# Rescheduled weight-split buffers in the shared key, value and query phases, with moved waits and steps in attention, the sample merge and the final norm

A Trainium2 kernel in raw Bass, reviewed for correctness before it was run.

## The reference

~~~python
import jax, jax.numpy as jnp
from jax import lax
import numpy as np
D_MODEL = 1024
BATCH = 1
SEQ = 1024
DEPTH = 2
DEC_BATCH = 8
DEC_SEQ = 8
PAST_LEN = 1024
PAGE_SIZE = 128
HEAD_DIM = 64
A_HEADS = 16
A_KV_HEADS = 4
A_GROUP = A_HEADS // A_KV_HEADS
A_WINDOW = 128
A_Q_W = A_HEADS * HEAD_DIM
A_KV_W = A_KV_HEADS * HEAD_DIM
A_QKV_WIDTH = A_Q_W + 2 * A_KV_W
B_SLOTS = 8
B_PATTERNS = ((128, 1), (512, 4), (2048, 16))
B_N_GROUPS = len(B_PATTERNS)
B_HEADS = B_N_GROUPS * B_SLOTS
B_MAX_WINDOW = max(w for w, _ in B_PATTERNS)
D_FF = -(-8 * D_MODEL // (3 * 256)) * 256
N_A_LAYERS = DEPTH // 2
N_B_LAYERS = DEPTH - N_A_LAYERS
BLOCK = 128
EPS = 1e-6
NEG = -1e30
kernel_name = 'yoco_swa_sink_dilated_decode_step'
def rms_norm(x, g):
    xf = x.astype(jnp.float32)
    y = xf * lax.rsqrt(jnp.mean(xf * xf, axis=-1, keepdims=True) + EPS)
    return y.astype(x.dtype) * g
def alibi_slopes(n):
    return jnp.asarray(2.0 ** (-8.0 * (np.arange(n) + 1) / n), dtype=jnp.float32)
def swiglu(x, w_gu, w_dn):
    gate, up = jnp.split(x @ w_gu, 2, axis=-1)
    return (jax.nn.silu(gate) * up) @ w_dn
def qkv_a(h, w_qkv):
    n, t = h.shape[:2]
    q, k, v = jnp.split(h @ w_qkv, [A_Q_W, A_Q_W + A_KV_W], axis=-1)
    return (q.reshape(n, t, A_KV_HEADS, A_GROUP, HEAD_DIM),
            k.reshape(n, t, A_KV_HEADS, HEAD_DIM),
            v.reshape(n, t, A_KV_HEADS, HEAD_DIM))
def shared_kv(x, g_kv, w_kv_s):
    n, t = x.shape[:2]
    k, v = jnp.split(rms_norm(x, g_kv) @ w_kv_s, 2, axis=-1)
    return k.reshape(n, t, B_SLOTS, HEAD_DIM), v.reshape(n, t, B_SLOTS, HEAD_DIM)
def banded_attention(q, k, v, slopes, dist_unit, max_dist, sinks=None):
    n, L, kh, g, d = q.shape
    nb = -(-L // BLOCK)
    pad = nb * BLOCK - L
    q = jnp.pad(q, ((0, 0), (0, pad), (0, 0), (0, 0), (0, 0)))
    k = jnp.pad(k, ((0, 0), (BLOCK, pad), (0, 0), (0, 0)))
    v = jnp.pad(v, ((0, 0), (BLOCK, pad), (0, 0), (0, 0)))
    qb = q.reshape(n, nb, BLOCK, kh, g, d)
    kb = k.reshape(n, nb + 1, BLOCK, kh, d)
    vb = v.reshape(n, nb + 1, BLOCK, kh, d)
    kc = jnp.concatenate([kb[:, :-1], kb[:, 1:]], axis=2)
    vc = jnp.concatenate([vb[:, :-1], vb[:, 1:]], axis=2)
    s = jnp.einsum('nbqhgd,nbkhd->nbhgqk', qb, kc).astype(jnp.float32) * HEAD_DIM ** -0.5
    qi = jnp.arange(BLOCK)[:, None]
    kj = jnp.arange(2 * BLOCK)[None, :]
    dist = BLOCK + qi - kj
    kpos = jnp.arange(nb)[:, None, None] * BLOCK + kj[None] - BLOCK
    valid = (dist >= 0) & (dist <= max_dist) & (kpos >= 0)
    s = s - slopes[None, None, :, :, None, None] * (dist_unit * dist).astype(jnp.float32)
    s = jnp.where(valid[None, :, None, None], s, NEG)
    lse = jax.nn.logsumexp(s, axis=-1)
    if sinks is not None:
        lse = jnp.logaddexp(lse, sinks.astype(jnp.float32)[None, None, :, :, None])
    p = jnp.exp(s - lse[..., None])
    o = jnp.einsum('nbhgqk,nbkhd->nbqhgd', p.astype(v.dtype), vc)
    o = o.reshape(n, nb * BLOCK, kh, g, d)[:, :L]
    lse = jnp.moveaxis(lse, -1, 2).reshape(n, nb * BLOCK, kh, g)[:, :L]
    return o, lse
def window_attention_sample(q, kc, vc, slopes, sinks):
    S = q.shape[1]
    W = kc.shape[1] - S
    s = jnp.einsum('bqhgd,bkhd->bhgqk', q, kc).astype(jnp.float32) * HEAD_DIM ** -0.5
    dist = (W + jnp.arange(S))[:, None] - jnp.arange(W + S)[None, :]
    valid = (dist >= 0) & (dist < A_WINDOW)
    s = s - slopes[None, :, :, None, None] * dist.astype(jnp.float32)
    s = jnp.where(valid, s, NEG)
    lse = jnp.logaddexp(jax.nn.logsumexp(s, axis=-1), sinks.astype(jnp.float32)[None, :, :, None])
    p = jnp.exp(s - lse[..., None])
    return jnp.einsum('bhgqk,bkhd->bqhgd', p.astype(vc.dtype), vc)
def to_sub(x, r):
    n, t = x.shape[:2]
    rest = x.shape[2:]
    x = jnp.swapaxes(x.reshape((n, t // r, r) + rest), 1, 2)
    return x.reshape((n * r, t // r) + rest)
def from_sub(x, n, r):
    L = x.shape[1]
    rest = x.shape[2:]
    x = jnp.swapaxes(x.reshape((n, r, L) + rest), 1, 2)
    return x.reshape((n, L * r) + rest)
def combine_groups(outs, lses):
    wts = jax.nn.softmax(jnp.stack(lses, axis=0), axis=0)
    return jnp.einsum('gnts,gntsd->ntsd', wts.astype(outs[0].dtype), jnp.stack(outs, axis=0))
def dilated_prompt(q, k, v, slopes):
    n = q.shape[0]
    outs, lses = [], []
    for gi, (w, r) in enumerate(B_PATTERNS):
        qs = to_sub(q[:, :, gi], r)[:, :, :, None]
        o, lse = banded_attention(qs, to_sub(k, r), to_sub(v, r), slopes[gi][:, None], r, w // r)
        outs.append(from_sub(o[:, :, :, 0], n, r))
        lses.append(from_sub(lse[..., 0], n, r))
    return combine_groups(outs, lses)
def dilated_sample(q, kc, vc, slopes):
    S = q.shape[1]
    W = kc.shape[1] - S
    outs, lses = [], []
    for gi, (w, r) in enumerate(B_PATTERNS):
        steps = jnp.arange(w // r + 1)
        idx = W + jnp.arange(S)[:, None] - r * steps[None, :]
        valid = idx >= 0
        idx = jnp.maximum(idx, 0)
        kg = kc[:, idx]
        vg = vc[:, idx]
        s = jnp.einsum('bshd,bskhd->bhsk', q[:, :, gi], kg).astype(jnp.float32) * HEAD_DIM ** -0.5
        s = s - slopes[gi][None, :, None, None] * (r * steps).astype(jnp.float32)
        s = jnp.where(valid[None, None], s, NEG)
        lse = jax.nn.logsumexp(s, axis=-1)
        p = jnp.exp(s - lse[..., None])
        outs.append(jnp.einsum('bhsk,bskhd->bshd', p.astype(vc.dtype), vg))
        lses.append(jnp.swapaxes(lse, 1, 2))
    return combine_groups(outs, lses)
def setup_inputs(seed: int = 0) -> dict:
    key = jax.random.key(seed)
    ks = jax.random.split(key, 18)
    wa = min(A_WINDOW, PAST_LEN)
    wb = min(B_MAX_WINDOW, PAST_LEN)
    def nrm(k, shape, scale=1.0):
        return scale * jax.random.normal(k, shape, jnp.float32)
    return {
        'x_prompt': nrm(ks[0], (BATCH, SEQ, D_MODEL)),
        'x_sample': nrm(ks[1], (DEC_BATCH, DEC_SEQ, D_MODEL)),
        'cache_a_k': nrm(ks[2], (N_A_LAYERS, DEC_BATCH, wa, A_KV_HEADS, HEAD_DIM)),
        'cache_a_v': nrm(ks[3], (N_A_LAYERS, DEC_BATCH, wa, A_KV_HEADS, HEAD_DIM)),
        'cache_b_k': nrm(ks[4], (DEC_BATCH, wb, B_SLOTS, HEAD_DIM)),
        'cache_b_v': nrm(ks[5], (DEC_BATCH, wb, B_SLOTS, HEAD_DIM)),
        'g_attn': 1.0 + nrm(ks[6], (DEPTH, D_MODEL), 0.05),
        'g_ffn': 1.0 + nrm(ks[7], (DEPTH, D_MODEL), 0.05),
        'w_qkv_a': nrm(ks[8], (N_A_LAYERS, D_MODEL, A_QKV_WIDTH), D_MODEL ** -0.5),
        'sinks_a': nrm(ks[9], (N_A_LAYERS, A_HEADS), 0.5),
        'w_o_a': nrm(ks[10], (N_A_LAYERS, A_Q_W, D_MODEL), A_Q_W ** -0.5),
        'g_kv': 1.0 + nrm(ks[11], (D_MODEL,), 0.05),
        'w_kv_s': nrm(ks[12], (D_MODEL, 2 * B_SLOTS * HEAD_DIM), D_MODEL ** -0.5),
        'w_q_b': nrm(ks[13], (N_B_LAYERS, D_MODEL, B_HEADS * HEAD_DIM), D_MODEL ** -0.5),
        'w_o_b': nrm(ks[14], (N_B_LAYERS, B_SLOTS * HEAD_DIM, D_MODEL), (B_SLOTS * HEAD_DIM) ** -0.5),
        'w_gate_up': nrm(ks[15], (DEPTH, D_MODEL, 2 * D_FF), D_MODEL ** -0.5),
        'w_down': nrm(ks[16], (DEPTH, D_FF, D_MODEL), D_FF ** -0.5),
        'g_final': 1.0 + nrm(ks[17], (D_MODEL,), 0.05),
    }
def reference(x_prompt, x_sample, cache_a_k, cache_a_v, cache_b_k, cache_b_v,
              g_attn, g_ffn, w_qkv_a, sinks_a, w_o_a, g_kv, w_kv_s, w_q_b, w_o_b,
              w_gate_up, w_down, g_final):
    slopes_a = alibi_slopes(A_HEADS).reshape(A_KV_HEADS, A_GROUP)
    slopes_b = alibi_slopes(B_HEADS).reshape(B_N_GROUPS, B_SLOTS)
    wa_p = min(A_WINDOW, x_prompt.shape[1])
    wb_p = min(B_MAX_WINDOW, x_prompt.shape[1])
    wa = cache_a_k.shape[2]
    wb = cache_b_k.shape[1]
    xp, xs = x_prompt, x_sample
    bp, tp = xp.shape[:2]
    bs, ts = xs.shape[:2]
    a_k_p, a_v_p, a_k_s, a_v_s = [], [], [], []
    for l in range(DEPTH):
        if l < N_A_LAYERS:
            hp = rms_norm(xp, g_attn[l])
            hs = rms_norm(xs, g_attn[l])
            qp, kp, vp = qkv_a(hp, w_qkv_a[l])
            qs, ks_, vs_ = qkv_a(hs, w_qkv_a[l])
            sink = sinks_a[l].reshape(A_KV_HEADS, A_GROUP)
            op, _ = banded_attention(qp, kp, vp, slopes_a, 1, A_WINDOW - 1, sink)
            kcs = jnp.concatenate([cache_a_k[l], ks_], axis=1)
            vcs = jnp.concatenate([cache_a_v[l], vs_], axis=1)
            osm = window_attention_sample(qs, kcs, vcs, slopes_a, sink)
            xp = xp + op.reshape(bp, tp, A_Q_W) @ w_o_a[l]
            xs = xs + osm.reshape(bs, ts, A_Q_W) @ w_o_a[l]
            a_k_p.append(kp[:, -wa_p:])
            a_v_p.append(vp[:, -wa_p:])
            a_k_s.append(kcs[:, -wa:])
            a_v_s.append(vcs[:, -wa:])
        else:
            if l == N_A_LAYERS:
                kbp, vbp = shared_kv(xp, g_kv, w_kv_s)
                kbs, vbs = shared_kv(xs, g_kv, w_kv_s)
                kcb = jnp.concatenate([cache_b_k, kbs], axis=1)
                vcb = jnp.concatenate([cache_b_v, vbs], axis=1)
            b = l - N_A_LAYERS
            hp = rms_norm(xp, g_attn[l])
            hs = rms_norm(xs, g_attn[l])
            qp = (hp @ w_q_b[b]).reshape(bp, tp, B_N_GROUPS, B_SLOTS, HEAD_DIM)
            qs = (hs @ w_q_b[b]).reshape(bs, ts, B_N_GROUPS, B_SLOTS, HEAD_DIM)
            op = dilated_prompt(qp, kbp, vbp, slopes_b)
            osm = dilated_sample(qs, kcb, vcb, slopes_b)
            xp = xp + op.reshape(bp, tp, B_SLOTS * HEAD_DIM) @ w_o_b[b]
            xs = xs + osm.reshape(bs, ts, B_SLOTS * HEAD_DIM) @ w_o_b[b]
        xp = xp + swiglu(rms_norm(xp, g_ffn[l]), w_gate_up[l], w_down[l])
        xs = xs + swiglu(rms_norm(xs, g_ffn[l]), w_gate_up[l], w_down[l])
    y_prompt = rms_norm(xp, g_final)
    y_sample = rms_norm(xs, g_final)
    return (y_prompt, y_sample,
            jnp.stack(a_k_p, axis=0), jnp.stack(a_v_p, axis=0), kbp[:, -wb_p:], vbp[:, -wb_p:],
            jnp.stack(a_k_s, axis=0), jnp.stack(a_v_s, axis=0), kcb[:, -wb:], vcb[:, -wb:])
_drawn_inputs = setup_inputs
def setup_inputs(seed=0):
    import zlib
    import numpy as np
    out = dict(_drawn_inputs(seed))
    spreads = {}
    factors = {}
    for name, (base, spread) in spreads.items():
        noise = np.random.default_rng([zlib.crc32(name.encode()), seed]).standard_normal(out[name].shape)
        drawn = base * np.exp(spread * noise) if base else spread * noise
        out[name] = __import__('jax').numpy.asarray(drawn.astype(out[name].dtype))
    for name, factor in factors.items():
        out[name] = (out[name] * factor).astype(out[name].dtype)
    return out
~~~

## The kernel before

This version passed the check below.

Parts that the change does not touch are left out, as marked.

~~~python
import numpy as np
import concourse.bass as bass
from concourse import mybir
from concourse.alu_op_type import AluOpType as ALU
F32 = mybir.dt.float32
F32R = mybir.dt.float32r
ACT = mybir.ActivationFunctionType
P = 128
DM = 1024
SEQ = 1024
NEWB, NEWT = 8, 8
NEW = NEWB * NEWT
TOK = SEQ + NEW
KT = DM // P
HD = 64
A_HEADS, A_KV, A_GRP = 16, 4, 4
B_SLOTS = 8
PATTERNS = ((128, 1), (512, 4), (2048, 16))
NG = len(PATTERNS)
DFF = -(-8 * DM // (3 * 256)) * 256
FT = DFF // P
PAST = 1024
EPS = 1e-6
NEG = -1e30
SCALE = HD ** -0.5
UNSCALE = 1.0 / SCALE
CH = ((0, 384), (384, 384), (768, TOK - 768))
MT = -(-TOK // P)
FCH = (FT,)
HALF = TOK // 2
CHK = HALF // 2
HP = KT // 2
PAIRS = FT // 2
CK = (3, 4, 4)
QP = KT // 2
NB = FT + QP * len(CK)
E7 = 7
UROW = B_SLOTS * HD + 2 * B_SLOTS
KEPT = 768
R16, R4, R1 = 512, 512, 128
SCOLS = R16 + R4 + R1 + NG * NEW
# ... lines 42 to 63 left out
PLAN = Plan()
NI, NROWS = E7 * NB, 2 * NB
ORDER = ("B11", "B21", "T2", "T3", "T1", "B22", "T4")
# ... lines 67 to 81 left out
OPERANDS = operand_blocks()
OPERAND_AT = {(c, e, k): i for i, (c, e, k, h) in enumerate(OPERANDS)}
NOP = len(OPERANDS)
PIECE_HOME = {}
# ... lines 86 to 99 left out
OPERANDS_IN = {(21, 3): range(0, 3), (21, 4): range(3, 6), (21, 5): range(6, 9), (21, 6): range(9, 12),
# ... lines 101 to 107 left out
PIECES_LO = (
# ... lines 109 to 112 left out
PIECES_HI = (
# ... lines 114 to 117 left out
PIECES_GAINED = (
    ["T30", "T10", "T31", "T11", "T32", "T12", "T33", "T13"],
    ["T10", "T30", "T11", "T31", "T12", "T32", "T13", "T33"])
PIECES_SUM = (
# ... lines 122 to 133 left out
def program(nc, t):
    from contextlib import ExitStack
    ctx = ExitStack()
    with ctx:
# ... lines 138 to 145 left out
        XT = at("XT", [P, KT * TOK], take(KT * W4))
        o_xh, o_xl = take(KT * W4 + 256), take(KT * W4 + 256)
        XH = at("XH", [P, KT * TOK + 64], o_xh, F32R)
        XL = at("XL", [P, KT * TOK + 64], o_xl, F32R)
        o_raw, o_wh, o_wl = take(8192), take(8192), take(8192)
        RAW = at("RAW", [P, 2, KT * P], o_raw)
        WH = at("WH", [P, 2, KT * P], o_wh, F32R)
        WL = at("WL", [P, 2, KT * P], o_wl, F32R)
        IDN = at("IDN", [P, P], take(512))
        ONES = at("ONES", [P, P], take(512))
        GAIN = at("GAIN", [P, 6 * KT], take(4 * 6 * KT))
        SINK = at("SINK", [P, 16], take(64))
        NSINK = at("NSINK", [P, 16], take(64))
        SINKS = at("SINKS", [P, 2], take(8))
        STD = at("STD", [P, 12], take(64))
        RST = at("RST", [P, 12], take(64))
        EPSB = at("EPSB", [P, 1], take(4))
        SM = at("SM", [P, 96], take(384))
        R = base[0]
# ... lines 165 to 167 left out
        SLH = [at(f"SLH{q}", [P, HP * P], o_slots[q], F32R) for q in range(4)]
        SLL = [at(f"SLL{q}", [P, HP * P], o_slots[q] + 4 * HP * P, F32R) for q in range(4)]
        ROWS = [at(f"ROW{r}", [P, KT * P], o) for r, o in enumerate((o_raw, o_raw + 4096, R + 69632, R + 52224))]
        XS = at("XS", [P, HP * P], R + 73728)
        o_xt = 16512
        o_hid = [R + 60928] + [o_xt + 2 * W4 * s for s in (3, 0, 1, 2)]
        GS = [at(f"GS{q}", [P, TOK], o_hid[q]) for q in range(5)]
        US = [at(f"US{q}", [P, TOK], o_hid[q] + W4) for q in range(5)]
# ... lines 176 to 181 left out
        HOMES = [("X", i) for i in range(16)] + [("R", i) for i in range(12)] + [("S", i) for i in range(2)]
        BH = {h: at(f"BH_{h[0]}{h[1]}", [P, HALF], home_parts(h)[0], F32R) for h in HOMES}
        BL = {h: at(f"BL_{h[0]}{h[1]}", [P, HALF], home_parts(h)[1], F32R) for h in HOMES}
        BF = {h: at(f"BF_{h[0]}{h[1]}", [P, HALF], home_parts(h)[1]) for h in HOMES}
        TH = {f"{name}{kk}": BH[h] for (name, kk), h in PIECE_HOME.items()}
        TL = {f"{name}{kk}": BL[h] for (name, kk), h in PIECE_HOME.items()}
        TF = {f"{name}{kk}": BF[h] for (name, kk), h in PIECE_HOME.items()}
        PLAINS = [dict(TF), dict(TF)]
# ... lines 190 to 193 left out
        UB = [at(f"UB{i}", [P, HALF], R + 56576 + H4 * i) for i in range(2)]
        SQ = at("SQ", [P, 2, TOK], R + 60928)
        RB, RBF = at("RB", [P, TOK], R + 71680), at("RBF", [P, TOK], R + 56576)
        SQS = at("SQS", [P, MT * P], R + 76032)
# ... lines 198 to 202 left out
        QA = at("QA", [P, 2, SEQ], R)
        KA = at("KA", [P, 2 * TOK], R + 8192)
        VA = at("VA", [P, MT, 256], R + 16896)
        TABA = at("TABA", [P, 16, 256], R + 26112)
        QNA = at("QNA", [P, 8, NEW], R + 42496)
        QNS = at("QNS", [P, 2, NEWB, 32], R + 44544)
        SA = at("SA", [P, 6, 2, 260], R + 46592)
        PA = [at("PA0", [P, 2, 512], R + 59072), at("PA1", [P, 2, 512], R)]
        SB = at("SB", [P, 3, 1024], o_wh)
        PT = at("PT", [P, 2, 512], o_wh + 12288)
        WHV = at("WHV", [P, 2, KT * P], R + 42496, F32R)
        WLV = at("WLV", [P, 2, KT * P], R + 50688, F32R)
        KCA = at("KCA", [P, NEWB, 2, P], R + 26112)
        VCA = at("VCA", [P, NEWB, 256], R + 63168)
        PSA = at("PSA", [P, NEWB, 192], R + 46592)
        PTA = at("PTA", [P, NEWB, P], R + 59072)
        PTN = at("PTN", [P, NEWB, P], R + 34304)
        TSA = at("TSA", [P, P + 120], R + 76032)
        QB = at("QB", [P, 12 * TOK], R)
        QBR = at("QBR", [P, 12 * TOK], R, F32R)
        KB = at("KB", [P, 4 * SEQ], R + 52224)
        KNB = at("KNB", [P, 4, NEW], R + 68608)
        VNB = at("VNB", [P, 512], R + 69632)
        VST = at("VST", [P, MT, 512], R)
        WH2 = at("WH2", [P, 2, KT * P], R + 18432, F32R)
        WL2 = at("WL2", [P, 2, KT * P], R + 26624, F32R)
        VG = [at("VG0", [P, 8, 512], o_xh), at("VG1", [P, 8, 512], o_xh + 16384)]
        KP = [at("KP4", [P, 4 * SEQ], o_xl), at("KP16", [P, 4 * SEQ], o_xl + 16384)]
        TAB = [at("TAB1", [P, 8, 256], o_raw), at("TAB4", [P, 8, 256], R + 71680), at("TAB16", [P, 8, P], o_raw)]
        ST = at("ST", [P, NG, 8, 16], o_xh + 32768)
        CM = at("CM", [P, 2, 8, 16], R + 71680)
        CW = at("CW", [P, NG, 8, 8], R + 72704)
        CS = at("CS", [P, NG, 8, 8], R + 73472)
        CB = at("CB", [P, 2, 512], o_xh + 28672)
        CT = [at("CT0", [P, 8, 8], R + 74240), at("CT1", [P, 8, 8], R + 74496)]
        TSB = at("TSB", [P, R16 + R4 + R1], R + 74752)
        KEY_HOMES, VALUE_HOMES = (R + 52224, o_xl), (o_xh + 16384, o_xh, o_wh + 4096)
        KC = [at(f"KC{b}", [P, 4, KEPT], KEY_HOMES[b % 2]) for b in range(NEWB)]
        VC = [at(f"VC{b}", [P, 6, 512], VALUE_HOMES[b % 3]) for b in range(NEWB)]
        SQN = [at("SQN0", [P, NG, 4, 32], o_xl + 32768), at("SQN1", [P, NG, 4, 32], o_xl + 12288)]
        TSW = at("TSW", [P, NG, 120], o_xl + 13824)
        OS = at("OS", [P, P], o_xl + 15264)
        PSB = at("PSB", [P, 2, SCOLS], o_xl + 16384)
        PTS = at("PTS", [P, 7, P], o_xl + 27136)
        PS = ctx.enter_context(nc.psum_tensor("PS", [P, 8, 512], F32))
# ... lines 248 to 256 left out
        S = {n: ctx.enter_context(nc.semaphore("s_" + n)) for n in names}
        xin = [ctx.enter_context(nc.semaphore(f"s_xin{k}")) for k in range(KT)]
        block = ctx.enter_context(nc.Block())
        ds = bass.ds
        hid = [nc.dram_tensor(f"hid{l}", (PAIRS, E7, P, HALF), F32, kind="Internal").ap() for l in range(2)]
        xsp = [nc.dram_tensor(f"xsp{l}", (KT, P, TOK), F32, kind="Internal").ap() for l in range(2)]
        def bank_parts(j):
            return ((PS[:, 3 * j:3 * j + 2, 0:384], 0, 768), (PS[:, 3 * j + 2:3 * j + 3, 0:CH[2][1]], 768, CH[2][1]))
        def like(ap, j_cols):
            return ap.rearrange("p (c n) -> p c n", c=2 if j_cols == 768 else 1)
        def loop(eng, lo, hi, body):
            if hi - lo == 1:
                body(lo)
            elif hi > lo:
                with eng.Fori(lo, hi, 1) as i:
                    body(i)
        def groups_done(eng, name):
            for j in range(2):
                eng.wait_ge(S[f"free{j}"], PLAN.groups[name] + PLAN.count[name] // 2)
        def keys_of(b):
            w = t["bk_in"]
# ... lines 278 to 297 left out
        CALLS = calls_b()
        C1, C2, C3 = 15, 27, len(CALLS)
        T_LAG, V_LAG = 2, 3
# ... lines 301 to 322 left out
        STEPS = 32
        TR_LAG, PV_LAG_A = 2, 3
# ... lines 325 to 329 left out
            return max(p - 1, 0) if p >= STEPS - 5 else p
        def bank_a(V):
            return 2 if V % 2 and V // 2 >= STEPS - 6 else 5
        def split_at(s, at):
            return 2 + s // 4 if s % 4 == at and s < STEPS else None
        OUT_AT = {25: (0, 1), 26: (2, 3), 27: (4,), 28: (5,), 31: (6,), 34: (7,)}
        def v_bank(which, m):
            return (6, 7, 0, 1, 2, 3, 4, 5)[(m + MT * (which == 2)) % 8]
        def v_phase(eng, s, which, dst, is_act):
            for m in range(0 if is_act else 1, MT, 2):
                if m == MT - 1:
                    eng.wait_ge(S["slab"], s + 2)
                else:
                    eng.wait_ge(S["vps"], (MT - 1) * which + m + 1)
# ... lines 344 to 366 left out
        ACC = (0, 6, 2, 4)
        ROW_BANKS = (6, 7, 0)
# ... lines 369 to 379 left out
        NORMED = {0: 0, 2: 1}
        def raw_count(s, j):
            return (s - j) // 2 + 1 if isinstance(s, int) else (s - j + 2) // 2
        PLAN_S = [0, 4, 4, 8, 8]
        PLAN_R = [0, 4, 7, 11, 14]
        @block.sync
        def _(sp):
            def slab(s, j, nk, src):
                if not (isinstance(s, int) and s < 2):
                    sp.wait_ge(S["wh"], s - 1)
                    sp.wait_ge(S["wl"], s - 1)
                sp.dma_start(RAW[:, j, 0:nk * P], src).then_inc(S[f"raw{j}"], 16)
            def slabs(name, w, skip=0, upto=None):
                s0, n, nk = PLAN.first[name], PLAN.count[name], PLAN.depth[name]
                def pair(i):
                    for j in range(2):
                        src = w[2 * i + j] if isinstance(i, int) else w[ds(2 * i + j, 1)].rearrange("a p n -> (a p) n")
# ... lines 397 to 427 left out
            def row_free(l, r):
                if r == 0:
                    sp.wait_ge(S["sa_outlo"] if l == 0 else S["sb_ol"], 4 if l == 0 else 16)
                    sp.wait_ge(S["slab"], PLAN.first[("oA", "oB")[l]] + 1)
                if r in (1, 2):
                    sp.wait_ge(S["wl"], PLAN.end(("oA", "oB")[l]) - (r == 1))
                if r == 3:
                    sp.wait_ge(S["sqs"], KT * (2 + 2 * l))
# ... lines 436 to 450 left out
            def spill(l, m):
                sp.wait_ge(S[f"free{m % 2}"], PLAN.groups[("oA", "oB")[l]] + m // 2 + 1)
                sp.dma_start(xsp[l][m], XT[:, m * TOK:(m + 1) * TOK]).then_inc(S["xsp"], 16)
            def all_stored(l, kp):
# ... lines 455 to 461 left out
            def store(l, f):
                F, kp, s = FT * l + f, f // 2, hidden_slot(f)
                q = f"hst{stored(l, kp)[0]}"
                G, U = GS[s], US[s]
# ... lines 466 to 480 left out
                sp.dma_start(hid[l][kp, 6], half(GS[hidden_slot(f - 1)], 1)).then_inc(S[q], 16)
            def load(l, lo, hi):
                for i in range(lo, hi):
                    c, e, k, h = OPERANDS[i]
# ... lines 485 to 608 left out
        def _(pool):
# ... lines 610 to 612 left out
            pool.wait_ge(S["gain"], 16)
            def scale(name, gain, lo=0, hi=None):
                s0, n = PLAN.first[name], PLAN.count[name]
                def pair(i):
                    for j in range(2):
                        s = s0 + 2 * i + j
# ... lines 619 to 664 left out
            groups_done(pool, "kB")
            pool.dma_start(t["bkT"], KB[:]).then_inc(S["rows_out"], 16)
            pool.dma_start(t["bkN"], KNB[:]).then_inc(S["rows_out"], 16)
            pool.wait_ge(S["vev_act"], 15)
            pool.wait_ge(S["vev_dve"], 12)
# ... lines 670 to 672 left out
            groups_done(pool, "qB")
            pool.wait_ge(S["slab"], PLAN.end("qB"))
            nc.gpsimd.memset(SQN[0][:], 0.0).then_inc(S["sb_zero"], 1)
            pool.wait_ge(S["sb_zero"], 1)
            def reorder(x, p):
                r = PATTERNS[1 + x][1]
                nc.gpsimd.tensor_copy(KP[x][:, p * SEQ:(p + 1) * SEQ].rearrange("p (r i) -> p r i", r=r),
                                      KB[:, p * SEQ:(p + 1) * SEQ].rearrange("p (i r) -> p r i", r=r)).then_inc(S["kperm"], 1)
            for x in range(2):
                for p in range(4):
# ... lines 683 to 734 left out
        def _(act):
            def split_hi(name, x, j, to=WH, after=2):
                s, nk = PLAN.first[name] + x, PLAN.depth[name]
                if after is not None and not (isinstance(s, int) and s < 2):
                    act.wait_ge(S["slab"], s + 1 - after)
                if name[0] == "o":
                    act.wait_ge(S[f"raw{j}"], 16 * raw_count(s, j))
                else:
                    act.wait_ge(S["scaled"], 2 + PLAN.scaled[name] + x + 1)
                nc.scalar.copy(to[:, j, 0:nk * P], RAW[:, j, 0:nk * P]).then_inc(S["wh"], 1)
            def t_phase(name, evac, prefetch=True):
                s0, n = PLAN.first[name], PLAN.count[name]
                def pair(i, last=False):
                    for j in range(2):
                        if not last:
                            split_hi(name, 2 * i + j + 2, j)
                        elif prefetch and PLAN.next(name) and not (j and name == "oA"):
                            split_hi(PLAN.next(name), j, j)
                        if evac:
                            evac(i, j, s0 + 2 * i + j)
                loop(act, 0, n // 2 - 1, pair)
                pair(n // 2 - 1, True)
            def start(name):
# ... lines 758 to 764 left out
            def high(k):
                nc.scalar.copy(XH[:, ds(k * TOK, TOK)], XT[:, ds(k * TOK, TOK)]).then_inc(S["xh"], 1)
            def roots(norm, columns=False):
                for c, (a, w) in enumerate(CH):
                    act.wait_ge(S["sums"], PLAN_S[norm] + c + 1)
# ... lines 770 to 774 left out
            def key_weights(j, lo):
                h = slice(lo * P, (lo + 4) * P)
                if lo == 0:
                    act.wait_ge(S["scaled"], j + 1)
                    nc.scalar.copy(WH[:, j, h], RAW[:, j, h]).then_inc(S["kwh"], 1)
                else:
                    act.wait_ge(S["scaled"], 2 + j + 1)
                    nc.scalar.copy(WH[:, j, h], RAW[:, j, h]).then_inc(S["wh"], 1)
            key_weights(0, 0)
            key_weights(1, 0)
# ... lines 785 to 824 left out
            def out_hi(k):
                if k < KT - 1:
                    act.wait_ge(S["a_free"], k + 1)
                else:
                    act.wait_ge(S["slab"], PLAN.end("qA"))
                act.wait_ge(S["a_out"], 2 * k + 2)
                nc.scalar.copy(XH[:, k * TOK:k * TOK + SEQ], XT[:, k * TOK:k * TOK + SEQ]).then_inc(S["ohi"], 1)
# ... lines 832 to 965 left out
            def output_tiles(l, name, norm):
                for m in range(KT):
# ... lines 968 to 970 left out
                    if m == KT - 1:
                        prepare(l, 2)
                    act.wait_ge(S[f"free{j}"], PLAN.groups[name] + m // 2 + 1)
                    if l == 0:
                        if m == KT - 1:
# ... lines 976 to 1004 left out
            def gate_up(l, f):
# ... lines 1006 to 1010 left out
                if (l, f) == (1, 0):
                    act.wait_ge(S["slab"], PLAN.end("oB"))
                    gained_for(1, "T3", 3)
                    for kk in range(HP):
# ... lines 1015 to 1105 left out
                    gate_up(l, f)
                for n in range(FT, NB):
                    down(l, n)
            output_tiles(0, "oA", 1)
            ffn(0)
            roots(2, True)
            t_phase("kB", None)
            act.wait_ge(S["rb"], PLAN_R[2] + 4)
            for j in range(2):
                split_hi("vB", 2 + j, j, WH2, 4)
            v_phase(act, PLAN.first["vB"], 1, lambda m: VST[:, m, 0:256], True)
            for j in range(2):
                split_hi("qB", j, j, WH, 3 + j)
            v_phase(act, PLAN.first["vB"] + 2, 2, lambda m: VST[:, m, 256:512], True)
            t_phase("qB", None, prefetch=False)
            act.wait_ge(S["slab"], PLAN.end("qB"))
            def exp_b(c, e):
                U, w = CALLS[c][e]
                g, p, blk = unit_b(U)
# ... lines 1125 to 1183 left out
            sample(1)
            def spread(lo, hi):
                for n in range(lo, hi):
                    merge_spread(n // 6, n // 3 % 2, n % 3)
            spread(0, 2)
            for b in range(NEWB):
                sample_keys(b)
                n = pieces(b)
                if n:
                    spread(3 * n[0] + 2, 3 * n[0] + 3)
                sample_norm(b)
                if b + 2 < NEWB:
                    sample(b + 2)
                sample_out(b)
                if n:
                    spread(3 * n[0] + 3, min(3 * n[-1] + 5, 24))
                if b % 2 == 1:
                    merge_hi(b // 2)
                if b == NEWB - 2:
                    act.wait_ge(S["sb_pv"], NEWB - 2)
                    act.wait_ge(S["rows_out"], 80)
# ... lines 1205 to 1232 left out
        @block.vector
        def _(dve):
            def split_lo(s, j, nk, hi=WH, lo=WL):
                dve.wait_ge(S["wh"], s + 1)
                nc.vector.tensor_tensor(lo[:, j, 0:nk * P], RAW[:, j, 0:nk * P], hi[:, j, 0:nk * P].bitcast(F32),
                                        ALU.subtract).then_inc(S["wl"], 1)
            def t_phase(name, evac, prefetch=True, peel=False):
                s0, n, nk = PLAN.first[name], PLAN.count[name], PLAN.depth[name]
                def pair(i, last=False):
                    for j in range(2):
                        s = s0 + 2 * i + j
                        if not last:
                            split_lo(s + 2, j, nk)
                        elif prefetch and PLAN.next_depth(name) and not (j and name == "oA"):
                            split_lo(s + 2, j, PLAN.next_depth(name))
                        if evac:
                            evac(i, j, s)
                if peel:
                    pair(0)
                loop(dve, int(peel), n // 2 - 1, pair)
# ... lines 1253 to 1260 left out
            def add_squares(norm, k, j):
# ... lines 1262 to 1266 left out
                else:
                    dve.wait_ge(S["sqs"], KT * norm + k)
                    nc.vector.tensor_tensor(SQS[:, 0:TOK], SQS[:, 0:TOK], square_home(norm, k, j), ALU.add).then_inc(S["sqs"], 1)
            def rstd(norm, columns=False):
                for c, (a, w) in enumerate(CH):
                    dve.wait_ge(S["std"], PLAN_S[norm] + c + 1)
                    nc.vector.reciprocal(RB[:, a:a + w], RB[:, a:a + w]).then_inc(S["rb"], 1)
                if columns:
                    dve.wait_ge(S["std"], PLAN_S[norm] + 4)
                    nc.vector.reciprocal(RST[:, 0:MT], STD[:, 0:MT]).then_inc(S["rb"], 1)
                dve.wait_ge(S["rb"], PLAN_R[norm] + 3 + columns)
            nc.vector.memset(XH[:, KT * TOK:].bitcast(F32), 0.0)
            nc.vector.memset(XL[:, KT * TOK:].bitcast(F32), 0.0)
            def key_weights(j, lo):
                h = slice(lo * P, (lo + 4) * P)
                dve.wait_ge(S["kwh" if lo == 0 else "wh"], j + 1)
                nc.vector.tensor_tensor(WL[:, j, h], RAW[:, j, h], WH[:, j, h].bitcast(F32),
                                        ALU.subtract).then_inc(S["kwl" if lo == 0 else "wl"], 1)
            key_weights(0, 0)
            key_weights(1, 0)
# ... lines 1287 to 1302 left out
            def evac_kA(i, j, s):
                dve.wait_ge(S["slab"], s + 1)
                times_rms(KA[:, j * TOK:j * TOK + 768], j, 0, 768)
                times_rms(KA[:, j * TOK + 768:(j + 1) * TOK], j, 768, 320).then_inc(S[f"free{j}"], 1)
# ... lines 1307 to 1310 left out
            v_phase(dve, PLAN.first["vA"], 0, lambda m: VA[:, m, :], False)
            def evac_rows(dst, new):
                def evac(i, j, s):
                    dve.wait_ge(S["slab"], s + 1)
                    n = 2 * i + j
                    times_rms(dst[:, ds(n * SEQ, 768)], j, 0, 768)
# ... lines 1317 to 1319 left out
            def queries_a(s):
                j = s % 2
                dve.wait_ge(S["slab"], PLAN.first["qA"] + s + 1)
                for off, w in ((0, 384), (384, 384), (768, 256)):
                    times_rms(QA[:, j, off:off + w], 0, off, w).then_inc(S["qev"], 1)
# ... lines 1325 to 1361 left out
            for s in range(STEPS + PV_LAG_A):
# ... lines 1363 to 1372 left out
                    sums_a(2 * s)
                x = split_at(s, 1)
                if x is not None:
                    split_lo(PLAN.first["qA"] + x, x % 2, KT)
                if s == STEPS - 4:
                    queries_new()
                for k in OUT_AT.get(s - 1, ()):
                    out_lo(k)
            dve.wait_ge(S["tsa"], 32)
            nc.vector.tensor_scalar(SINKS[:, 1:2], SINKS[:, 0:1], -1.0, None, ALU.mult).then_inc(S["nsink"], 1)
            dve.wait_ge(S["nsink"], 2)
            for b in range(NEWB):
                dve.wait_ge(S["sa_s"], b + 1)
# ... lines 1386 to 1434 left out
            def prepare(l, y):
# ... lines 1436 to 1442 left out
                src = (side(gate, 0, w), side(gate, 1, w), side(gate, 0, w), side(up, 0, w), tiles_of(XS, w), side(gate, 1, w),
                       side(up, 1, w))[e]
                nc.vector.tensor_tensor(lo, src, hi, ALU.subtract).then_inc(S["gwl"], 1)
                if e == 0:
                    dve.wait_ge(*row_ready(l, n, 1))
# ... lines 1448 to 1654 left out
            def down(l, n):
# ... lines 1656 to 1660 left out
                def step(k, out, a, b):
                    dve.wait_ge(S["rev"], D + k - 1)
                    nc.vector.tensor_tensor(out, a, b, ALU.add).then_inc(S["rev"], 1)
                def after(e):
                    dve.wait_ge(*item_done(l, y + e))
                if q == 0:
# ... lines 1667 to 1754 left out
                    split_lo(PLAN.first["kB"] + 1, 1, KT)
                    add_squares(2, 6, 0)
                    add_squares(2, 7, 1)
            output_tiles(0, "oA", 1)
            ffn(0)
            rstd(2, True)
            t_phase("kB", evac_rows(KB, KNB))
            for j in range(2):
                split_lo(PLAN.first["vB"] + 2 + j, j, KT, WH2, WL2)
            v_phase(dve, PLAN.first["vB"], 1, lambda m: VST[:, m, 0:256], False)
            for j in range(2):
                split_lo(PLAN.first["qB"] + j, j, KT)
            v_phase(dve, PLAN.first["vB"] + 2, 2, lambda m: VST[:, m, 256:512], False)
            dve.wait_ge(S["vev_act"], 15)
            nc.vector.tensor_copy(VNB[:], VST[:, 8, :]).then_inc(S["vnew"], 1)
            dve.wait_ge(S["vnew"], 1)
            dve.wait_ge(S["vst_out"], 32)
            s0 = PLAN.first["qB"]
            for n in range(PLAN.count["qB"]):
                if n < PLAN.count["qB"] - 2:
                    split_lo(s0 + n + 2, n % 2, KT)
                dve.wait_ge(S["slab"], s0 + n + 1)
                store_q(n, n % 2, PATTERNS[n // 4][1])
            def scores_b(c):
# ... lines 1779 to 1793 left out
            def out_b(c):
                U = CALLS[c][-1][0]
# ... lines 1796 to 1801 left out
            def probs_b(c):
# ... lines 1803 to 1805 left out
                nc.vector.tensor_copy(PT[:, 0, :], PS[:, 2, :]).then_inc(S["pev0"], 1)
            dve.wait_ge(S["slab"], PLAN.end("qB"))
            for s in range(C3 + V_LAG):
                if s < C3:
# ... lines 1810 to 1880 left out
            def sample_out(b):
                for kk in range(2):
                    dve.wait_ge(S["sb_oh"], 2 * b + kk + 1)
                    src = PS[64 * kk:64 * kk + 64, 7, P:2 * P].rearrange("p (a n) -> p a n", a=4)[:, :, 8 * kk:8 * kk + 8]
                    hi, lo = (outputs(QBR, z)[64 * kk:64 * kk + 64, :, SEQ + b * NEWT:SEQ + (b + 1) * NEWT] for z in (1, 2))
                    nc.vector.tensor_tensor(lo, src, hi.bitcast(F32), ALU.subtract).then_inc(S["sb_ol"], 1)
            sample(0)
            coefficients()
# ... lines 1889 to 1910 left out
            def last_reciprocal(h):
# ... lines 1912 to 1914 left out
                nc.vector.reciprocal(rst[0:16, :, 2:3], std[0:16, :, 2:3]).then_inc(S["trst"], 1)
            def last_product(h, k):
                dve.wait_ge(S["trow"], 6 + 2 - h)
                dve.wait_ge(S["yg"], k + 2 if k < KT - 2 else 8 if h else 9)
                y = XT[:, k * TOK:(k + 2) * TOK].rearrange("p (t h c n) -> p t h c n", t=2, h=2, c=2)[:, :, h]
                b = 2 * (1 - h)
                nc.vector.tensor_tensor(y, y, PS[:, b:b + 2, 0:CHK].unsqueeze(1).to_broadcast([P, 2, 2, CHK]), ALU.mult).then_inc(S["yt"], 1)
            last_reciprocal(1)
            add_half(7, 0, 4)
            last_product(1, 0)
            last_reciprocal(0)
            for h, k in ((1, 2), (1, 4), (1, 6), (0, 0), (0, 2), (0, 4), (0, 6)):
                last_product(h, k)
        @block.tensor
        def _(pe):
            mm = nc.tensor.matmul
            def tiles(x, first=0):
                return lambda k, a, n: x[:, (k + first) * TOK + a:(k + first) * TOK + a + n]
            def slab(s, j, nk, hi, lo, fill, operand, release=False):
                pe.wait_ge(S["wl"], s + 1)
                if not (isinstance(fill, int) and fill == 0):
                    pe.wait_ge(S[f"free{j}"], fill)
                for k in range(nk):
                    if operand:
                        operand(k)
                    for n, (w, x) in enumerate(((WH, hi), (WH, lo), (WL, hi))):
                        for c, (a, width) in enumerate(CH):
                            ins = mm(PS[:, 3 * j + c, 0:width], w[:, j, k * P:(k + 1) * P], x(k, a, width),
                                     start=(k == 0 and n == 0), stop=(k == nk - 1 and n == 2))
                    if release and k < nk - 1:
                        ins.then_inc(S["xfree"], 1)
                ins.then_inc(S["slab"], 1)
            def t_phase(name, hi, lo, operand, norm=None, columns=False, last=False, release=False):
                s0, n, nk, g0 = PLAN.first[name], PLAN.count[name], PLAN.depth[name], PLAN.groups[name]
                def pair(i, free=False):
                    for j in range(2):
                        if name == "kB" and isinstance(i, int) and i == 0:
                            pe.wait_ge(S["rev"], 10 * len(CK) * QP - 1 + j)
                        slab(s0 + 2 * i + j, j, nk, hi, lo, g0 + i, operand, free and j == 1)
                        if norm is not None and isinstance(i, int) and i + j == 0:
                            sums(norm, columns)
                if norm is not None:
                    pair(0)
                loop(pe, 0 if norm is None else 1, n // 2 - last - release, pair)
                if release:
                    pair(n // 2 - 1, True)
                if last:
                    slab(s0 + n - 2, 0, nk, hi, lo, g0 + n // 2 - 1, operand)
            def sums(norm, columns=False):
                pe.wait_ge(S["sqs"], KT * (norm + 1))
                for c, (a, w) in enumerate(CH):
                    if c == 2:
                        pe.wait_ge(S["std"], PLAN_S[norm] + 1)
                    mm(PS[:, 6 + c % 2, 0:w], ONES[:], SQS[:, a:a + w], start=True, stop=True).then_inc(S["sums"], 1)
                if columns:
                    pe.wait_ge(S["std"], PLAN_S[norm] + 2)
                    for m in range(MT):
                        ins = mm(PS[:, 7, m:m + 1], SQS[:, m * P:(m + 1) * P], ONES[:, 0:1], start=True, stop=True)
                    ins.then_inc(S["sums"], 1)
            def v_phase(s, which, norm, hi=WH, lo=WL, after=None):
                pe.wait_ge(S["wl"], s + 2)
                for m in range(MT):
                    n = m + MT * (which == 2)
# ... lines 1978 to 1989 left out
                    if m == MT - 1:
                        ins.then_inc(S["slab"], 2)
                    else:
                        ins.then_inc(S["vps"], 1)
# ... lines 1994 to 1998 left out
            XHT, XLT = tiles(XH), tiles(XL)
# ... lines 2000 to 2005 left out
            def sum_chunk(c):
                a, w = CH[c]
                mm(PS[:, 6 + c % 2, 0:w], ONES[:], SQS[:, a:a + w], start=True, stop=True).then_inc(S["sums"], 1)
            def sum_columns():
                for m in range(MT):
                    ins = mm(PS[:, 7, m:m + 1], SQS[:, m * P:(m + 1) * P], ONES[:, 0:1], start=True, stop=True)
                ins.then_inc(S["sums"], 1)
            for k in range(KT):
                pe.wait_ge(S["xh"], k + 1)
                for j in range(2):
                    if k == 0:
                        pe.wait_ge(S["kwh"], j + 1)
                    if k == 4:
                        pe.wait_ge(S["wh"], j + 1)
                    key_chunks(j, k, 0, WH, XH)
                for j in range(2):
                    if k == 0:
                        pe.wait_ge(S["kwl"], j + 1)
                    if k == 4:
                        pe.wait_ge(S["wl"], j + 1)
                    key_chunks(j, k, 1, WL, XH)
                if k == KT - 1:
# ... lines 2028 to 2030 left out
                for j in range(2):
                    ins = key_chunks(j, k, 2, WH, XL)
                    if k == KT - 1:
                        ins.then_inc(S["slab"], 1)
                        if j == 0:
                            pe.wait_ge(S["std"], 2)
# ... lines 2037 to 2042 left out
            def dense_a(s, k):
                j, first = s % 2, PLAN.first["qA"]
                if k == 0:
                    pe.wait_ge(S["wl"], first + s + 1)
                for n, (w, x) in enumerate(((WH, XH), (WH, XL), (WL, XH))):
                    for c, (a, width) in enumerate(CH):
                        if k == 0 and n == 0 and s:
                            if c < 2:
                                pe.wait_ge(S["qev"], 3 * (s - 1) + c + 1)
                            else:
                                pe.wait_ge(S[f"free{1 - j}"], PLAN.groups["qA"] + (s - 1) // 2 + 1)
                        ins = mm(PS[:, c, 0:width], w[:, j, k * P:(k + 1) * P], x[:, k * TOK + a:k * TOK + a + width],
                                 start=(k == 0 and n == 0), stop=(k == KT - 1 and n == 2))
                if k == KT - 1:
                    ins.then_inc(S["slab"], 1)
                elif s == KT - 1:
                    ins.then_inc(S["a_free"], 1)
# ... lines 2060 to 2071 left out
            def transposes_a(V):
# ... lines 2073 to 2077 left out
                elif V // 2 == STEPS - 6:
                    pe.wait_ge(S["a_pev1"], p)
                    pe.wait_ge(S["free1"], PLAN.groups["oA"])
                else:
                    pe.wait_ge(S[f"a_pev{V % 2}"], p)
# ... lines 2083 to 2170 left out
            for j in range(2):
                pe.wait_ge(S["wl"], PLAN.first["oA"] + j + 1)
                for k in range(KT):
                    at = KT * j + k
# ... lines 2175 to 2185 left out
            for j in range(2):
                for k in range(KT):
                    ins = dense_o(j, k, (2,))
                ins.then_inc(S["slab"], 1)
            def rest_o(i, free=False):
                for j in range(2):
                    slab(PLAN.first["oA"] + 2 * i + j, j, KT, XHT, XLT, PLAN.groups["oA"] + i, None, free and j == 1)
            loop(pe, 1, 3, rest_o)
            rest_o(3, True)
            def operand(l, n, e, k):
                if n < FT:
                    name = f"{ORDER[e]}{k}"
# ... lines 2198 to 2231 left out
            def bank_turn(l, n, a):
                if n == 0:
                    for j in ((0,), (), (0, 1), (1,))[a]:
                        pe.wait_ge(S[f"free{j}"], PLAN.groups[("oA", "oB")[l]] + KT // 2)
                elif n <= FT:
                    pe.wait_ge(S["gev"], 7 * (FT * l + n - 1) + (5, 2, 6, 7)[a])
# ... lines 2238 to 2266 left out
                product(l, n, 6, 3)
            def ffn(l):
                for n in range(NB):
                    seven(l, n)
            ffn(0)
            t_phase("kB", XHT, XLT, xn_ready(2), 2, True)
            v_phase(PLAN.first["vB"], 1, 2, after="kB")
            v_phase(PLAN.first["vB"] + 2, 2, 2, WH2, WL2)
            v_read(3)
            t_phase("qB", XHT, XLT, None)
            groups_done(pe, "qB")
            def scores_b(c):
                if c >= 2:
                    pe.wait_ge(S["ttr"], CALLS[c - 2][-1][0] + 1)
                for e, (U, w) in enumerate(CALLS[c]):
                    g, p, blk = unit_b(U)
                    if g and U % 32 == 0:
# ... lines 2284 to 2316 left out
                ins.then_inc(S["pv"], 1)
            for s in range(C3 + V_LAG):
                if s < C3:
                    scores_b(s)
                if s >= V_LAG:
                    values_b(s - V_LAG)
                if 0 <= s - T_LAG < C3:
                    transposes_b(s - T_LAG)
            def sample_scores(b):
                sq, kc = SQN[b % 2], KC[b]
                pe.wait_ge(S["sb_stage"], 2 * b + 2)
                pe.wait_ge(S[f"kc{b % 2}"], 16 * (b // 2 + 1))
                if b:
# ... lines 2330 to 2403 left out
            part = lambda z: lambda k, a, n: QBR[:, (NG * k + z) * TOK + a:(NG * k + z) * TOK + a + n]
            t_phase("oB", part(1), part(2), lambda k: pe.wait_ge(S["c_lo"], k + 1))
            ffn(1)
            def last_columns(h):
# ... lines 2408 to 2414 left out
            def last_rows(h):
# ... lines 2416 to 2422 left out
                ins.then_inc(S["trow"], 1)
            pe.wait_ge(S["rev"], 10 * 2 * len(CK) * QP - 1)
            last_columns(1)
            last_rows(1)
# ... lines 2427 to 2478 left out
def kernel(**inputs):
# ... lines 2480 to 2518 left out
    t = {n: nc.dram_tensor(f"in_{n}", a.shape, F32, kind="ExternalInput").ap() for n, a in feed.items()}
    t |= {n: nc.dram_tensor(f"out_{n}", s, F32, kind="ExternalOutput").ap() for n, s in outs.items()}
    t["u"] = nc.dram_tensor("u", (NG, SEQ, UROW), F32, kind="Internal").ap()
# ... lines 2522 to 2542 left out
~~~

## The change

The change removes stalls at phase boundaries of a fused decoder kernel. The first two value slabs and the first two query slabs now use the spare weight pair `WH2`/`WL2`, and the other two value slabs use `WH`/`WL`, so each split can start before the preceding slabs have left the tensor engine. The tensor engine may also begin the dilated scores while the last query slab is still being evacuated. On the scalar and vector engines, low-part splits, coefficient spreads and final products move to places where the engine would otherwise wait.

~~~diff
--- before.py
+++ after.py
@@ -332,8 +332,9 @@
             return 2 if V % 2 and V // 2 >= STEPS - 6 else 5
         def split_at(s, at):
             return 2 + s // 4 if s % 4 == at and s < STEPS else None
         OUT_AT = {25: (0, 1), 26: (2, 3), 27: (4,), 28: (5,), 31: (6,), 34: (7,)}
+        LOW_AT = {26: (0, 1), 28: (2, 3), 29: (4,), 30: (5,), 32: (6,)}
         def v_bank(which, m):
             return (6, 7, 0, 1, 2, 3, 4, 5)[(m + MT * (which == 2)) % 8]
         def v_phase(eng, s, which, dst, is_act):
             for m in range(0 if is_act else 1, MT, 2):
@@ -741,14 +742,16 @@
                     act.wait_ge(S[f"raw{j}"], 16 * raw_count(s, j))
                 else:
                     act.wait_ge(S["scaled"], 2 + PLAN.scaled[name] + x + 1)
                 nc.scalar.copy(to[:, j, 0:nk * P], RAW[:, j, 0:nk * P]).then_inc(S["wh"], 1)
-            def t_phase(name, evac, prefetch=True):
+            def t_phase(name, evac, prefetch=True, turn=None):
                 s0, n = PLAN.first[name], PLAN.count[name]
                 def pair(i, last=False):
                     for j in range(2):
                         if not last:
                             split_hi(name, 2 * i + j + 2, j)
+                        elif turn is not None:
+                            split_hi(PLAN.next(name), j, j, turn, 4)
                         elif prefetch and PLAN.next(name) and not (j and name == "oA"):
                             split_hi(PLAN.next(name), j, j)
                         if evac:
                             evac(i, j, s0 + 2 * i + j)
@@ -1108,15 +1111,15 @@
                     down(l, n)
             output_tiles(0, "oA", 1)
             ffn(0)
             roots(2, True)
-            t_phase("kB", None)
+            t_phase("kB", None, turn=WH2)
             act.wait_ge(S["rb"], PLAN_R[2] + 4)
             for j in range(2):
-                split_hi("vB", 2 + j, j, WH2, 4)
+                split_hi("vB", 2 + j, j, WH, 3 + j)
             v_phase(act, PLAN.first["vB"], 1, lambda m: VST[:, m, 0:256], True)
             for j in range(2):
-                split_hi("qB", j, j, WH, 3 + j)
+                split_hi("qB", j, j, WH2, 3 + j)
             v_phase(act, PLAN.first["vB"] + 2, 2, lambda m: VST[:, m, 256:512], True)
             t_phase("qB", None, prefetch=False)
             act.wait_ge(S["slab"], PLAN.end("qB"))
             def exp_b(c, e):
@@ -1188,15 +1191,18 @@
             spread(0, 2)
             for b in range(NEWB):
                 sample_keys(b)
                 n = pieces(b)
+                early = len(n) == 1 and 3 * n[0] + 4 < 24
                 if n:
-                    spread(3 * n[0] + 2, 3 * n[0] + 3)
+                    spread(3 * n[0] + 2, 3 * n[0] + 3 + early)
                 sample_norm(b)
+                if early:
+                    spread(3 * n[0] + 4, 3 * n[0] + 5)
                 if b + 2 < NEWB:
                     sample(b + 2)
                 sample_out(b)
-                if n:
+                if n and not early:
                     spread(3 * n[0] + 3, min(3 * n[-1] + 5, 24))
                 if b % 2 == 1:
                     merge_hi(b // 2)
                 if b == NEWB - 2:
@@ -1235,15 +1241,17 @@
             def split_lo(s, j, nk, hi=WH, lo=WL):
                 dve.wait_ge(S["wh"], s + 1)
                 nc.vector.tensor_tensor(lo[:, j, 0:nk * P], RAW[:, j, 0:nk * P], hi[:, j, 0:nk * P].bitcast(F32),
                                         ALU.subtract).then_inc(S["wl"], 1)
-            def t_phase(name, evac, prefetch=True, peel=False):
+            def t_phase(name, evac, prefetch=True, peel=False, turn=None):
                 s0, n, nk = PLAN.first[name], PLAN.count[name], PLAN.depth[name]
                 def pair(i, last=False):
                     for j in range(2):
                         s = s0 + 2 * i + j
                         if not last:
                             split_lo(s + 2, j, nk)
+                        elif turn is not None:
+                            split_lo(s + 2, j, nk, *turn)
                         elif prefetch and PLAN.next_depth(name) and not (j and name == "oA"):
                             split_lo(s + 2, j, PLAN.next_depth(name))
                         if evac:
                             evac(i, j, s)
@@ -1375,9 +1383,9 @@
                 if x is not None:
                     split_lo(PLAN.first["qA"] + x, x % 2, KT)
                 if s == STEPS - 4:
                     queries_new()
-                for k in OUT_AT.get(s - 1, ()):
+                for k in LOW_AT.get(s, ()):
                     out_lo(k)
             dve.wait_ge(S["tsa"], 32)
             nc.vector.tensor_scalar(SINKS[:, 1:2], SINKS[:, 0:1], -1.0, None, ALU.mult).then_inc(S["nsink"], 1)
             dve.wait_ge(S["nsink"], 2)
@@ -1757,14 +1765,14 @@
                     add_squares(2, 7, 1)
             output_tiles(0, "oA", 1)
             ffn(0)
             rstd(2, True)
-            t_phase("kB", evac_rows(KB, KNB))
+            t_phase("kB", evac_rows(KB, KNB), turn=(WH2, WL2))
             for j in range(2):
-                split_lo(PLAN.first["vB"] + 2 + j, j, KT, WH2, WL2)
+                split_lo(PLAN.first["vB"] + 2 + j, j, KT)
             v_phase(dve, PLAN.first["vB"], 1, lambda m: VST[:, m, 0:256], False)
             for j in range(2):
-                split_lo(PLAN.first["qB"] + j, j, KT)
+                split_lo(PLAN.first["qB"] + j, j, KT, WH2, WL2)
             v_phase(dve, PLAN.first["vB"] + 2, 2, lambda m: VST[:, m, 256:512], False)
             dve.wait_ge(S["vev_act"], 15)
             nc.vector.tensor_copy(VNB[:], VST[:, 8, :]).then_inc(S["vnew"], 1)
             dve.wait_ge(S["vnew"], 1)
@@ -1921,31 +1929,32 @@
                 nc.vector.tensor_tensor(y, y, PS[:, b:b + 2, 0:CHK].unsqueeze(1).to_broadcast([P, 2, 2, CHK]), ALU.mult).then_inc(S["yt"], 1)
             last_reciprocal(1)
             add_half(7, 0, 4)
             last_product(1, 0)
+            last_product(1, 2)
             last_reciprocal(0)
-            for h, k in ((1, 2), (1, 4), (1, 6), (0, 0), (0, 2), (0, 4), (0, 6)):
+            for h, k in ((1, 4), (1, 6), (0, 0), (0, 2), (0, 4), (0, 6)):
                 last_product(h, k)
         @block.tensor
         def _(pe):
             mm = nc.tensor.matmul
             def tiles(x, first=0):
                 return lambda k, a, n: x[:, (k + first) * TOK + a:(k + first) * TOK + a + n]
-            def slab(s, j, nk, hi, lo, fill, operand, release=False):
+            def slab(s, j, nk, hi, lo, fill, operand, release=False, wh=WH, wl=WL):
                 pe.wait_ge(S["wl"], s + 1)
                 if not (isinstance(fill, int) and fill == 0):
                     pe.wait_ge(S[f"free{j}"], fill)
                 for k in range(nk):
                     if operand:
                         operand(k)
-                    for n, (w, x) in enumerate(((WH, hi), (WH, lo), (WL, hi))):
+                    for n, (w, x) in enumerate(((wh, hi), (wh, lo), (wl, hi))):
                         for c, (a, width) in enumerate(CH):
                             ins = mm(PS[:, 3 * j + c, 0:width], w[:, j, k * P:(k + 1) * P], x(k, a, width),
                                      start=(k == 0 and n == 0), stop=(k == nk - 1 and n == 2))
                     if release and k < nk - 1:
                         ins.then_inc(S["xfree"], 1)
                 ins.then_inc(S["slab"], 1)
-            def t_phase(name, hi, lo, operand, norm=None, columns=False, last=False, release=False):
+            def t_phase(name, hi, lo, operand, norm=None, columns=False, last=False, release=False, skip=0):
                 s0, n, nk, g0 = PLAN.first[name], PLAN.count[name], PLAN.depth[name], PLAN.groups[name]
                 def pair(i, free=False):
                     for j in range(2):
                         if name == "kB" and isinstance(i, int) and i == 0:
@@ -1954,9 +1963,9 @@
                         if norm is not None and isinstance(i, int) and i + j == 0:
                             sums(norm, columns)
                 if norm is not None:
                     pair(0)
-                loop(pe, 0 if norm is None else 1, n // 2 - last - release, pair)
+                loop(pe, skip if norm is None else 1, n // 2 - last - release, pair)
                 if release:
                     pair(n // 2 - 1, True)
                 if last:
                     slab(s0 + n - 2, 0, nk, hi, lo, g0 + n // 2 - 1, operand)
@@ -2269,13 +2278,16 @@
                 for n in range(NB):
                     seven(l, n)
             ffn(0)
             t_phase("kB", XHT, XLT, xn_ready(2), 2, True)
-            v_phase(PLAN.first["vB"], 1, 2, after="kB")
-            v_phase(PLAN.first["vB"] + 2, 2, 2, WH2, WL2)
+            v_phase(PLAN.first["vB"], 1, 2, WH2, WL2, after="kB")
+            v_phase(PLAN.first["vB"] + 2, 2, 2)
             v_read(3)
-            t_phase("qB", XHT, XLT, None)
-            groups_done(pe, "qB")
+            for j in range(2):
+                slab(PLAN.first["qB"] + j, j, KT, XHT, XLT, PLAN.groups["qB"], None, wh=WH2, wl=WL2)
+            t_phase("qB", XHT, XLT, None, skip=1)
+            pe.wait_ge(S["free0"], PLAN.groups["qB"] + PLAN.count["qB"] // 2)
+            pe.wait_ge(S["free1"], PLAN.groups["qB"] + PLAN.count["qB"] // 2 - 1)
             def scores_b(c):
                 if c >= 2:
                     pe.wait_ge(S["ttr"], CALLS[c - 2][-1][0] + 1)
                 for e, (U, w) in enumerate(CALLS[c]):
@@ -2319,8 +2331,10 @@
                 if s < C3:
                     scores_b(s)
                 if s >= V_LAG:
                     values_b(s - V_LAG)
+                if s == T_LAG:
+                    pe.wait_ge(S["free1"], PLAN.groups["qB"] + PLAN.count["qB"] // 2)
                 if 0 <= s - T_LAG < C3:
                     transposes_b(s - T_LAG)
             def sample_scores(b):
                 sq, kc = SQN[b % 2], KC[b]
~~~

## The check

The check is the build for the chip, then a run in the instruction-level simulator with its race detector on. The run must end, and the outputs must be finite and agree with the reference within bounds. The ways it can end:

A. it passes
B. a data race: two accesses to the same memory (SBUF, PSUM or DRAM) that nothing orders, a PSUM bank conflict among them
C. a semaphore race: a wait that different increments can meet, or an increment or clear that is not ordered with a wait and can change what the wait sees
D. deadlock or hang: instructions wait on each other for ever, whether the build finds the cycle, the simulator stops, or the run times out
E. NaN or inf turns up in an output or on the way
F. wrong values: finite, but they differ from the reference by more than the check allows
G. a read of memory that was never written or still holds another tile's data, or an access out of bounds
H. the build refuses the kernel: no space, an operand or instruction that the hardware rules do not allow, or a check of the builder such as low-precision accumulation
I. the chip stops the program with an error

## The review, before the run

**Weight pairs (kB, vB, qB).** With four kB and four vB slabs, vB 0 and 1 go to `WH2` under `split_hi(PLAN.next(name), j, j, turn, 4)`. This waits for `slab` >= first_kB+1+j, so kB slab 0 is complete. `WH2`/`WL2` occupy R+18432 to R+34816, which the FFN operand homes appear to cover. PE consumes those operands in order before kB. VST ends at R+18432 and KB starts at R+52224, so neither overlaps.

vB 2 and 3 go to `WH` with `after` = 3+j, which waits for `slab` >= first_vB. Every kB read of `WH`/`WL` is then over. qB 0 and 1 go to `WH2` and wait for `slab` >= first_vB+2, which is the end of the value pass that read it. qB 2 and 3 return to `WH` at `slab` >= first_qB+1+j, after the second value pass.

The vector engine's `split_lo` waits on `wh`, so it inherits each of these orders. PE uses matching pairs: `v_phase(..., WH2, WL2, after="kB")`, the default for the second pass, then explicit `slab(... wh=WH2, wl=WL2)`. The order and number of `wh`, `wl` and `slab` increments do not change.

**QB over WH2.** QB covers R to R+52224. `store_q(0)` may run while PE reads qB slab 1, but tile 0 ends at R+4352. Every later store waits for `slab` >= s0+2 or more, when both `WH2` slabs are consumed. This holds for a group-major or a pair-major tile order.

**Query loop.** Two explicit slabs and `skip=1` cover pairs 0 and 1 to 5 once each. The fill values stay g0+i.

**Start of scores: least trusted.** PE now needs all of `free0` but one fewer `free1`. Slab 11 may still be read from banks 3, 4 and 5 during `scores_b(0)` and `scores_b(1)`. The full `free1` wait comes at `s == T_LAG`, before the first transposes; values start at step 3. This is safe only if the scores stay out of banks 3, 4 and 5. If call 1 writes 3/4 or 4/5, it races with the vector engine's read, and the Trainium skill's PSUM page calls same-bank access by two engines a collision. The bank choice is not shown, but the wait sits where it belongs if transposes are the first users of 3 to 5. The data side is safe: early calls read group 0 queries (tiles n = 0 to 3), and slab 11 is group 2. Banks 6 and 7 are covered through the `vev_act` and `vst_out` waits that precede the stores.

**Spread order.** For one piece i the sequence is still 3i+2, 3i+3, 3i+4, now earlier on the scalar engine. `CB` has two slots, so 3i+3 needs `merge_row` 3i+1 and 3i+4 needs `merge_row` 3i+2. The old order already needed `merge_row` 3i before `sample_norm(b)`. A deadlock would need one of the piece's `merge_row` steps to depend on scalar work that now stands behind the spread waiting for it (`sample_norm(b)`, `sample(b + 2)` or `sample_out(b)`), which is unlikely but not visible. Two-piece steps keep the old order, and i = 7 is excluded.

**`LOW_AT`.** Tiles 0, 1 and 6 keep their steps; 2, 3, 4 and 5 move one step later. Tile 7 was never reached by this loop (s stops at 34). No split precedes its `out_hi`. The trailing `dense_o(j, k, (2,))` pass appears to be the only reader of the low parts, after the attention work, so no cycle follows.

**Final products.** `yt` order is unchanged. `last_product(1, 2)` needs `trow` 7 and `yg` 4, neither apparently dependent on `last_reciprocal(0)`.

**Shapes and numerics.** Both weight pairs have the same shape and float32r type, and the arithmetic is unchanged. No new space is allocated.

Chances: A 66%, B 15%, C 2%, D 10%, E 1%, F 3%, G 1%, H 1%, I 1%.

Forecast: A

## The result

The version passed the check. It also gave the right result on a Trainium2 chip.

## Which parts matter

Each of these was run through the same check:

- the change without its part at lines 1958 to 2323 (from `loop(pe, 0 if norm is None else 1, n // 2 - last - release, pair)`) of the kernel before: failed with a data race ("RaceCondition: Single-core race (core 0) / WRITE(WH_53) without proper synchronization with prior op READ(WH_53) which is PE instruction #8094, but this WRITE is only synchronized with PE instructions through #8092. / Prior Instruction I-20917 :  PE Matmult out=[dt.float32@PS_set+3072:[[4096, 128], [1, 256]]] in=[dt.float32r@WH_53_set:[[2048, 128], [1024, 2], [1, 128]], dt.float32r@XL_51_set:[[8768, 128], [1, 128]]] start_tensor_calc=False stop_tensor_calc=False tile_size=(128, 128) tile_position=(0, 0) ")

## Why

**Three parties must agree on one pair per slab.** The scalar engine writes the high part, the vector engine writes the low part, and the tensor engine reads both. After the change they agree.

| Slabs | Pair | Scalar engine | Tensor engine |
|---|---|---|---|
| vB 0, 1 | `WH2`/`WL2` | `t_phase("kB", None, turn=WH2)` | `v_phase(PLAN.first["vB"], 1, 2, WH2, WL2, after="kB")` |
| vB 2, 3 | `WH`/`WL` | `split_hi("vB", 2 + j, j, WH, 3 + j)` | `v_phase(PLAN.first["vB"] + 2, 2, 2)` |
| qB 0, 1 | `WH2`/`WL2` | `split_hi("qB", j, j, WH2, 3 + j)` | `slab(..., wh=WH2, wl=WL2)` |

**The run without a part decides this.** It took out the tensor-engine edits from the loop bound to the `T_LAG` wait, so the first value pass read `WH` again. The other engines kept the new pairs.

The reported prior read has output offset 3072, which is bank 6 at 512 columns a bank. It is 256 columns wide and takes two slabs of `WH`. The first vB pass uses bank 6 at m = 0 and m = 8. The second uses it at m = 7, but with the part left out it reads `WH2`. So the read belongs to the first pass.

The printed report does not name the writer. The change makes vB 2 and 3 the next split into `WH`, and that copy waits for `slab` >= first_vB+2+j+1-(3+j) = first_vB. That covers kB and nothing of the value pass. The wait is enough only when the first pass reads `WH2`.

**Low parts.** `split_lo` has no `slab` wait. It waits for `wh` at s + 1, so it inherits the wait in front of the matching high copy. `*turn` and the swapped arguments keep source and destination in one pair. A vector-engine phase left on the default pair would have subtracted the wrong `WH` (not run).

**Reuse of `WH2`.**
- The first use waits for the first kB slabs, which follow the FFN matmuls in tensor-engine order.
- qB 0 and 1 wait for `slab` >= first_vB+2, the end of the pass that read vB 0 and 1.
- `WH2`/`WL2` lie at R+18432 to R+34816, under QB tiles 4 to 7. `dve.wait_ge(S["slab"], s0 + n + 1)` lets only the first store run while slab 1 is being read. If that store fills tile 0, it ends at R+4352; the body of `store_q` is left out.

**Query loop.** `skip=1` leaves pairs 1 to 5 to the loop and pair 0 to the explicit slabs. Without it pair 0 would run twice and push `slab` ahead of its waiters (not run).

**Early scores.** Slab 11 sits in banks 3 to 5 until the last `free1`. The full wait stands at `s == T_LAG`, in front of the first transposes but after `scores_b(2)`. So three score calls precede it. Call 2 also waits on `ttr`, whose incrementer is left out. The last store stands before the vector engine's score loop, and the printed wait in front of it is on `slab`, so the two `free1` waits close no cycle in the code as printed.

**What is not settled.** The run without a part removed the pair swap, the loop bound and both `free1` waits together and stopped at the first race. It does not show that each is needed. The score banks are left out; only the runs that passed speak for them. `LOW_AT`, the spread order and the order of the final products were not tried separately.

## On a chip

This version gave the right result on a Trainium2 chip, so a simulator pass is not the only evidence. By the Trainium skill's page on PSUM, the chip does not arbitrate when two engines meet in one bank and quadrant, so the banks of the early scores beside the last evacuation are worth checking in the full code. One good run does not cover every timing.

## The review in hindsight

The forecast was right, and the step that decided it was the comparison of pairs across engines: "PE uses matching pairs: `v_phase(..., WH2, WL2, after="kB")`, the default for the second pass". The run with the tensor-engine part left out failed in that spot. The review's count of `slab` >= first_vB for vB 2 and 3 also shows why the wait covers kB alone.

There is one real slip, under `LOW_AT`: `rest_o` passes `XLT` as well, so `dense_o(j, k, (2,))` is not the only reader of the low parts. `rest_o` stands later in tensor-engine order, so no cycle follows from it.

One other step was not argued in full. The review says slab 11 may still be read "during `scores_b(0)` and `scores_b(1)`". In the printed loop, `scores_b(s)` stands above the new wait at `s == T_LAG`, and `T_LAG` is 2, so `scores_b(2)` also comes before it. That call has a wait on `ttr`, which may order it, but the review did not bring that in. If the vector engine's score loop raises `ttr`, call 2 follows the last store and the review's two calls are right; if not, the bank condition it stated has to hold for call 2 as well. Neither point harmed the forecast.

Ranking a data race as the likeliest failure was sound, since that is how the partial change failed.

## What to carry to other kernels

When slabs change places between two buffers, write a table of slab, buffer, writer and reader, and check every engine against it. When the next writer of a buffer waits for less, check whether the buffer's readers moved too: here a wait on the end of kB passed with the swapped reads, and the run without them reported a race. When a wait moves inside a pipelined loop, list every call that now runs before it, in the earlier trips and above it in the same trip.
